# A change to a kernel

A Trainium2 kernel in Tile. Each change is traced through the code before it is run; then its result is given, and at the end why.

## The inputs

From the reference program:

~~~python
D_MODEL = 1024
BATCH = 1
SEQ = 1024
DEPTH = 1
CHUNK = 64
MIX_WIDTH = D_MODEL
POOL_WIDTH = D_MODEL // 2
POOL_GROUPS = 4
POOL_GROUP_DIM = POOL_WIDTH // POOL_GROUPS
POOL_WINDOWS = (2, 4, 8, 16)
GDN_WIDTH = MIX_WIDTH - POOL_WIDTH
GDN_HEADS = 4
GDN_HEAD_DIM = GDN_WIDTH // GDN_HEADS
CONV_WIDTH = 4
D_FF = 4 * D_MODEL
EPS = 1e-6
IN_WIDTH = POOL_WIDTH + 4 * GDN_WIDTH + 2 * GDN_HEADS
kernel_name = "hybrid_pool_gdn_trunk"
_drawn_inputs = setup_inputs
def setup_inputs(seed: int = 0) -> dict:
    key = jax.random.key(seed)
    ks = jax.random.split(key, 16)
    nrm = jax.random.normal
    H, Dh = GDN_HEADS, GDN_HEAD_DIM
    x = nrm(ks[0], (BATCH, SEQ, D_MODEL), jnp.float32)
    norm_mix = 1.0 + 0.02 * nrm(ks[1], (DEPTH, D_MODEL), jnp.float32)
    w_in = nrm(ks[2], (DEPTH, D_MODEL, IN_WIDTH), jnp.float32) * D_MODEL ** -0.5
    conv_w = nrm(ks[3], (DEPTH, CONV_WIDTH, 3 * GDN_WIDTH), jnp.float32) * CONV_WIDTH ** -0.5
    w_pool = nrm(ks[4], (DEPTH, POOL_GROUPS, POOL_GROUP_DIM, POOL_GROUP_DIM), jnp.float32) * POOL_GROUP_DIM ** -0.5
    pool_scale = 1.0 + 0.1 * nrm(ks[5], (DEPTH, POOL_WIDTH), jnp.float32)
    a_log = jnp.log(jax.random.uniform(ks[6], (DEPTH, H), jnp.float32, 1.0, 16.0))
    dt = jnp.exp(jax.random.uniform(ks[7], (DEPTH, H), jnp.float32, math.log(1e-3), math.log(1e-1)))
    dt_bias = dt + jnp.log(-jnp.expm1(-dt))
    gdn_norm = 1.0 + 0.02 * nrm(ks[8], (DEPTH, Dh), jnp.float32)
    w_out = nrm(ks[9], (DEPTH, MIX_WIDTH, D_MODEL), jnp.float32) * MIX_WIDTH ** -0.5
    norm_mlp = 1.0 + 0.02 * nrm(ks[10], (DEPTH, D_MODEL), jnp.float32)
    w_up = nrm(ks[11], (DEPTH, D_MODEL, D_FF), jnp.float32) * D_MODEL ** -0.5
    w_down = nrm(ks[12], (DEPTH, D_FF, D_MODEL), jnp.float32) * D_FF ** -0.5
    norm_final = 1.0 + 0.02 * nrm(ks[13], (D_MODEL,), jnp.float32)
    return {"x": x, "norm_mix": norm_mix, "w_in": w_in, "conv_w": conv_w, "w_pool": w_pool,
            "pool_scale": pool_scale, "a_log": a_log, "dt_bias": dt_bias, "gdn_norm": gdn_norm,
            "w_out": w_out, "norm_mlp": norm_mlp, "w_up": w_up, "w_down": w_down,
            "norm_final": norm_final}
def setup_inputs(seed=0):
    import zlib
    import numpy as np
    out = dict(_drawn_inputs(seed))
    spreads = {}
    factors = {'norm_mix': 3.284,
     'gdn_norm': 20.044,
     'norm_mlp': 11.431,
     'norm_final': 20.313,
     'pool_scale': 2.874}
    for name, (base, spread) in spreads.items():
        noise = np.random.default_rng([zlib.crc32(name.encode()), seed]).standard_normal(out[name].shape)
        drawn = base * np.exp(spread * noise) if base else spread * noise
        out[name] = __import__('jax').numpy.asarray(drawn.astype(out[name].dtype))
    for name, factor in factors.items():
        out[name] = (out[name] * factor).astype(out[name].dtype)
    return out
~~~

## The kernel

This version passes the check below.

~~~python
from contextlib import ExitStack
import concourse.bass as bass
import concourse.tile as tile
from concourse import mybir
from concourse._compat import with_exitstack
F32 = mybir.dt.float32
F32R = mybir.dt.float32r
F16 = mybir.dt.float16
AF = mybir.ActivationFunctionType
ALU = mybir.AluOpType
PSUM = bass.MemoryType.PSUM
P = 128
D = 1024
S = 1024
FF = 4096
KT = D // P
NT = S // P
NH = 4
HALF = 512
CH = HALF // P
EPS = 1e-6
@with_exitstack
def hybrid_trunk(ctx, tc, x, norm_mix, w_in, conv_w, w_pool, pool_scale, a_log, dt_bias,
                 gdn_norm, w_out, norm_mlp, w_up, w_down, norm_final, out):
    nc = tc.nc
    V, A, G, T = nc.vector, nc.scalar, nc.gpsimd, nc.tensor
    class Clocked:
        now = 0.0
        def matmul(self, out, lhsT, rhs, start, stop):
            n = 1
            for d in rhs.shape[1:]:
                n *= d
            rate = {F16: n, F32R: n if n >= 256 else 4 * n}.get(rhs.dtype, 4 * max(n, P))
            self.now += rate / 2400
            T0.matmul(out, lhsT, rhs, start=start, stop=stop)
        def transpose(self, out, in_, identity):
            self.now += 2 * P / 2400
            T0.transpose(out, in_, identity)
    T0, T = T, Clocked()
    ctx.enter_context(tc.manual_schedule(engines={mybir.EngineType.PE}))
    x2, out2 = x[0], out[0]
    w_in2, w_out2, w_up2, w_down2 = w_in[0], w_out[0], w_up[0], w_down[0]
    def opened(**kw):
        c = tc.tile_pool(**kw)
        return c, c.__enter__()
    def close(c):
        c.__exit__(None, None, None)
    const = ctx.enter_context(tc.tile_pool(name="const", bufs=1))
    ws = ctx.enter_context(tc.tile_pool(name="ws", bufs=2))
    big = ctx.enter_context(tc.tile_pool(name="big", bufs=9))
    psa = ctx.enter_context(tc.tile_pool(name="psa", bufs=2, space=PSUM))
    def acc_bank():
        return psa.tile([P, HALF], F32, name="acc", tag="acc")
    def big_tile(nm, shape, dt=F32):
        return big.tile([P] + shape, dt, name=nm, tag="big")
    xin = {}
    def load_x(i):
        xin[i] = []
        for j in range(2):
            t = big_tile("xin", [2, D])
            for e in range(2):
                r0 = (CH * i + 2 * j + e) * P
                nc.sync.dma_start(out=t[:, e, :], in_=x2[r0:r0 + P, :])
            xin[i].append(t)
    ident = const.tile([P, P], F32, name="ident")
    G.memset(ident, 1.0)
    G.affine_select(ident, ident, pattern=[[-1, P]], compare_op=ALU.is_equal, fill=0.0, base=0, channel_multiplier=1)
    mhalf = const.tile([P, 4], F32, name="mhalf")
    G.memset(mhalf, -0.5)
    gpc, gp = opened(name="gp", bufs=1, side="right")
    psgc, psg = opened(name="psg", bufs=6, space=PSUM)
    upc, upp = opened(name="up", bufs=1)
    cvc, cvp = opened(name="cv", bufs=2, side="right")
    def turned(nm, *srcs):
        n = sum(src.shape[0] for src in srcs)
        rows = cvp.tile([n, P], F32, name=f"r{nm}", tag="cy")
        r0 = 0
        for src in srcs:
            nc.sync.dma_start(out=rows[r0:r0 + src.shape[0]], in_=src)
            r0 += src.shape[0]
        return rows, const.tile([P, n], F32, name=nm)
    def turn_rows(rows, cols):
        n = cols.shape[-1]
        pc = work_bank()
        T.transpose(pc[:, :n], rows, ident[:n, :n])
        A.copy(cols, pc[:, :n])
    def work_bank():
        return psg.tile([P, HALF], F32, name="bank", tag="bank")
    load_x(0)
    nmix_rows, nmix = turned("nmix", norm_mix[0].rearrange("(k p) -> k p", p=P))
    turn_rows(nmix_rows, nmix)
    last = {}
    def split_w(src, shape, eng, hp=None, ht="wh", lt="wl", bufs=5, rp=None, rbufs=3):
        raw = (rp or ws).tile(shape, F32, name="raw", tag="raw", bufs=rbufs)
        last["load"] = nc.sync.dma_start(out=raw, in_=src)
        hp = hp or ws
        hi = hp.tile(shape, F32R, name=ht, tag=ht, bufs=bufs)
        lo = hp.tile(shape, F32R, name=lt, tag=lt, bufs=bufs)
        A.copy(hi, raw)
        eng.tensor_tensor(lo, raw, hi.bitcast(F32), op=ALU.subtract)
        return hi, lo
    def mm3(acc, wh, wl, mh, ml, first, last):
        T.matmul(acc, wh, mh, start=first, stop=False)
        T.matmul(acc, wh, ml, start=False, stop=False)
        T.matmul(acc, wl, mh, start=False, stop=last)
    def mm3_steps(acc, wh, wl, mh, ml, first, last):
        T.matmul(acc, wh, mh, start=first, stop=False)
        yield
        T.matmul(acc, wh, ml, start=False, stop=False)
        yield
        T.matmul(acc, wl, mh, start=False, stop=last)
        yield
    def rsqrt(s):
        n = s.shape[-1]
        last["rsqrt"] = G.tensor_tensor(s, s, mhalf[:, :n], op=ALU.pow)
    def rms_rstd(src, junk, st):
        A.activation(junk, src, AF.Square, accum_out=st)
        V.tensor_scalar(st, st, 1.0 / D, EPS, op0=ALU.mult, op1=ALU.add)
        rsqrt(st)
    def rms_tokens(src, xn):
        st = ws.tile([P, 1], F32, name="st", tag="st", bufs=4)
        rms_rstd(src, xn, st)
        V.tensor_scalar(xn, src, st, None, op0=ALU.mult)
    def turn(xs, k, pt, js=range(4)):
        for j in js:
            T.transpose(pt[:, j * P:(j + 1) * P], xs[j][:, k * P:(k + 1) * P], ident)
    def weigh(pt, k, hi, lo, nw):
        A.activation(hi, pt, AF.Copy, scale=nw[:, k:k + 1])
        last["lo"] = V.scalar_tensor_tensor(lo, pt, nw[:, k:k + 1], hi, op0=ALU.mult, op1=ALU.subtract)
    def u_part(i, q):
        return [upp.tile([P, 4, HALF], F32R, name=f"u{m}{i}", tag=f"u{m}", bufs=2) for m in "hl"]
    def norm_u(i):
        xs = []
        for j in range(2):
            xn = big_tile("xn", [2, D])
            for e in range(2):
                rms_tokens(xin[i][j][:, e, :], xn[:, e, :])
                xs.append(xn[:, e, :])
        return xs
    xs = norm_u(0)
    u = [([], []), ([], [])]
    banks = [acc_bank() if k < 2 else work_bank() for k in range(KT)]
    for j in range(4):
        for k in range(KT):
            turn(xs, k, banks[k], [j])
    for q in range(2):
        th, tl = u_part(0, q)
        for k in range(4):
            weigh(banks[4 * q + k], 4 * q + k, th[:, k, :], tl[:, k, :], nmix)
            u[0][0].append(th[:, k, :])
            u[0][1].append(tl[:, k, :])
    wv = w_in2.rearrange("(k p) c -> p k c", p=P)
    def in_weights(col, eng):
        return [split_w(wv[:, 2 * b:2 * b + 2, col:col + 256], [P, 2, 256], eng) for b in range(4)]
    first_weights = in_weights(512 + 512, G)
    ready = ExitStack()
    for what in ("load", "rsqrt", "lo"):
        ready.enter_context(tc.issue_after(last[what].ins))
    rows, cols = turned("cols", conv_w[0].rearrange("i (t p) -> (i t) p", p=P),
                        pool_scale[0].rearrange("(k p) -> k p", p=P), gdn_norm,
                        norm_mlp[0].rearrange("(k p) -> k p", p=P))
    pscale, gnorm, nmlp = cols[:, 48:52], const.tile([P, 1], F32, name="gnorm"), cols[:, 53:61]
    alog_b = const.tile([P, NH], F32, name="alog_b")
    dtb_b = const.tile([P, NH], F32, name="dtb_b")
    nc.sync.dma_start(out=alog_b, in_=a_log.broadcast_to([P, NH]))
    nc.sync.dma_start(out=dtb_b, in_=dt_bias.broadcast_to([P, NH]))
    wab_r = const.tile([P, KT, 8], F32, name="wab_r")
    nc.sync.dma_start(out=wab_r, in_=w_in2[:, 2560:2568].rearrange("(k p) c -> p k c", p=P))
    wab = const.tile([P, KT, 16], F32R, name="wab")
    V.tensor_copy(wab[:, :, 0:8], wab_r)
    V.tensor_tensor(wab[:, :, 8:16], wab_r, wab[:, :, 0:8], op=ALU.subtract)
    A.activation(alog_b, alog_b, AF.Exp)
    V.tensor_scalar(alog_b, alog_b, -1.0, None, op0=ALU.mult)
    low_t = cvp.tile([P, P], F32, name="low_t", tag="cy")
    G.memset(low_t, 1.0)
    G.affine_select(low_t, low_t, pattern=[[-1, P]], compare_op=ALU.is_gt, fill=0.0, base=0, channel_multiplier=1)
    u_r = const.tile([P, P], F32R, name="u_r")
    V.tensor_copy(u_r, low_t)
    ones_f = cvp.tile([P, P], F32, name="ones_f", tag="cy")
    G.memset(ones_f, 1.0)
    ones_r = const.tile([P, P], F32R, name="ones_r")
    V.tensor_copy(ones_r, ones_f)
    ones_c = const.tile([P, 1], F32, name="ones_c")
    G.memset(ones_c, 1.0)
    ident_h = const.tile([P, P], F16, name="ident_h")
    V.tensor_copy(ident_h, ident)
    upto = const.tile([P, P], F32, name="upto")
    V.tensor_tensor(upto, ones_f, low_t, op=ALU.subtract)
    upto_r = const.tile([P, P], F32R, name="upto_r")
    V.tensor_copy(upto_r, upto)
    lev = []
    for l in range(7):
        b = 1 << l
        m = const.tile([P, P], F16, name=f"lev{l}")
        nb = P // (2 * b)
        m3 = m.rearrange("p (n q) -> p n q", q=2 * b)
        G.memset(m3[:, :, 0:b], 0.0)
        G.memset(m3[:, :, b:2 * b], -1.0)
        G.affine_select(m3, m3, pattern=[[-2 * b, nb], [0, 2 * b]], compare_op=ALU.is_ge, fill=0.0, base=0,
                        channel_multiplier=1)
        G.affine_select(m3, m3, pattern=[[2 * b, nb], [0, 2 * b]], compare_op=ALU.is_gt, fill=0.0, base=b,
                        channel_multiplier=-1)
        lev.append(m)
    cnt_i = const.tile([P, 16], mybir.dt.int32, name="cnt_i")
    G.iota(cnt_i, pattern=[[1, 16]], base=1, channel_multiplier=0)
    rcnt = const.tile([P, 16], F32, name="rcnt")
    V.tensor_copy(rcnt, cnt_i)
    V.reciprocal(rcnt, rcnt)
    chalo = const.tile([P, 12, 3], F32, name="chalo")
    phalo = const.tile([P, NH, 16], F32, name="phalo")
    ready.close()
    flags, strands = {}, []
    def done(name, after=0.0):
        flags[name] = T.now + after
    def start(g):
        strands.append([g, T.now])
    def advance():
        for st in strands:
            if isinstance(st[1], str):
                if st[1] not in flags:
                    continue
                st[1] = flags[st[1]]
            if st[1] <= T.now:
                try:
                    r = next(st[0])
                    st[1] = r if isinstance(r, str) else T.now + r
                except StopIteration:
                    strands.remove(st)
                return True
        return False
    def run(dense):
        for r in dense:
            until = T.now + (r if isinstance(r, float) else 0.0)
            while T.now < until or isinstance(r, str) and not flags.get(r, T.now + 1) <= T.now:
                if not advance():
                    T.now += 0.1
            while advance():
                pass
    def finish():
        while strands:
            if not advance():
                T.now += 0.1
    sm = [P, CH, NH]
    def gates(i, hi, lo, res):
        def small(nm, dt=F32, keep=False):
            return const.tile(sm, dt, name=f"{nm}{i}" if keep else nm, tag=f"{nm}{i}" if keep else nm)
        pa = work_bank()
        for k in range(KT):
            T.matmul(pa[:16], wab[:, k, :], hi[k], start=(k == 0), stop=False)
            T.matmul(pa[:16], wab[:, k, :], lo[k], start=False, stop=(k == KT - 1))
        abT = cvp.tile([16, HALF], F32, name="abT", tag="cy")
        A.copy(abT, pa[:16])
        yield 1.5
        pa = work_bank()
        for c in range(CH):
            T.transpose(pa[:, c * 16:(c + 1) * 16], abT[:, c * P:(c + 1) * P], ident[:16, :16])
        ab2 = const.tile([P, CH, 16], F32, name="ab2", tag="ab2")
        A.copy(ab2, pa[:, :CH * 16].rearrange("p (c e) -> p c e", e=16))
        ab = const.tile([P, CH, 8], F32, name="ab", tag="ab")
        V.tensor_tensor(ab, ab2[:, :, 0:8], ab2[:, :, 8:16], op=ALU.add)
        ga, gr, ge, gu, gs = small("ga"), small("gr"), small("ge"), small("gu"), small("gs")
        g_hi, g_lo = small("g_hi", F32R, True), small("g_lo", F32R, True)
        beta, kds, egl, eg, neg = (small(nm, keep=True) for nm in ("beta", "kds", "egl", "eg", "neg"))
        V.tensor_tensor(ga, ab[:, :, 0:4], dtb_b.unsqueeze(1).broadcast_to(sm), op=ALU.add)
        V.tensor_scalar(gs, ga, -1.0, None, op0=ALU.mult)
        V.tensor_tensor(gs, ga, gs, op=ALU.max)
        A.activation(ge, gs, AF.Exp, scale=-1.0)
        V.tensor_scalar(gu, ge, 1.0, None, op0=ALU.add)
        V.tensor_scalar(gs, gu, -1.0, None, op0=ALU.add)
        V.tensor_tensor(gs, ge, gs, op=ALU.subtract)
        V.reciprocal(gr, gu)
        V.tensor_tensor(gs, gs, gr, op=ALU.mult)
        A.activation(gu, gu, AF.Ln)
        V.tensor_tensor(gu, gu, gs, op=ALU.add)
        V.tensor_scalar(ga, ga, 0.0, None, op0=ALU.max)
        V.tensor_tensor(ga, ga, gu, op=ALU.add)
        V.tensor_tensor(ga, ga, alog_b.unsqueeze(1).broadcast_to(sm), op=ALU.mult)
        V.tensor_copy(g_hi, ga)
        V.tensor_tensor(g_lo, ga, g_hi, op=ALU.subtract)
        A.activation(ge, ab[:, :, 4:8], AF.Exp, scale=-1.0)
        V.tensor_scalar(ge, ge, 1.0, None, op0=ALU.add)
        V.reciprocal(beta, ge)
        yield 6.0
        pg = work_bank()
        n = CH * NH
        for o, w in ((0, u_r), (n, ones_r), (2 * n, upto_r)):
            for first, g in ((True, g_hi), (False, g_lo)):
                T.matmul(pg[:, o:o + n], w, g.rearrange("p c h -> p (c h)"), start=first, stop=not first)
        A.activation(kds, pg[:, 0:n].rearrange("p (c h) -> p c h", h=NH), AF.Exp)
        V.tensor_tensor(kds, kds, beta, op=ALU.mult)
        A.activation(egl, pg[:, n:2 * n].rearrange("p (c h) -> p c h", h=NH), AF.Exp)
        A.activation(eg, pg[:, 2 * n:3 * n].rearrange("p (c h) -> p c h", h=NH), AF.Exp)
        V.tensor_scalar(neg, eg, -1.0, None, op0=ALU.mult)
        res[i] = g_hi, g_lo, beta, kds, egl, eg, neg
        done(f"gates{i}", 1.5)
    def conv_silu(i, acc, t, dst):
        cr = cvp.tile([P, 3 + HALF], F32, name="cr", tag="cr")
        if i == 0:
            V.memset(cr[:, 0:3], 0.0)
        else:
            V.tensor_copy(cr[:, 0:3], chalo[:, t, :])
        A.copy(cr[:, 3:], acc)
        if i == 0:
            V.tensor_copy(chalo[:, t, :], cr[:, HALF:HALF + 3])
        cy = cvp.tile([P, HALF], F32, name="cy", tag="cy")
        tap = [cols[:, e * 12 + t:e * 12 + t + 1] for e in range(4)]
        A.activation(cy, acc, AF.Copy, scale=tap[3])
        for e in range(3):
            V.scalar_tensor_tensor(cy, cr[:, e:e + HALF], tap[e], cy, op0=ALU.mult, op1=ALU.add)
        A.activation(dst, cy, AF.Tanh, scale=0.5)
        V.scalar_tensor_tensor(dst, dst, 1.0, cy, op0=ALU.add, op1=ALU.mult)
    def pool_group(i, acc, g, dst):
        w = 2 << g
        W = 16 + HALF
        pr = cvp.tile([P, W], F32, name="pr", tag="cr")
        if i == 0:
            V.memset(pr[:, 0:16], 0.0)
        else:
            V.tensor_copy(pr[:, 0:16], phalo[:, g, :])
        A.copy(pr[:, 16:], acc)
        if i == 0:
            V.tensor_copy(phalo[:, g, :], pr[:, HALF:HALF + 16])
        cur, n = pr, 1
        while n < w:
            nxt = cvp.tile([P, W], F32, name="nxt", tag="cy")
            V.tensor_copy(nxt[:, 0:n], cur[:, 0:n])
            V.tensor_tensor(nxt[:, n:], cur[:, n:], cur[:, :W - n], op=ALU.add)
            cur, n = nxt, 2 * n
        o = 16
        if i == 0:
            hd = const.tile([P, 16], F32, name="hd", tag="gr")
            V.tensor_scalar(hd, rcnt, 1.0 / w, None, op0=ALU.max)
            V.tensor_tensor(hd, hd, cur[:, 16:32], op=ALU.mult)
            V.tensor_tensor(pr[:, 16:32], hd, pr[:, 16:32], op=ALU.subtract)
            o = 32
        V.scalar_tensor_tensor(pr[:, o:], cur[:, o:], 1.0 / w, pr[:, o:], op0=ALU.mult, op1=ALU.subtract)
        wr = cvp.tile([P, P], F32, name="wr", tag="wr", bufs=1)
        nc.sync.dma_start(out=wr, in_=w_pool[0, g])
        wgh = cvp.tile([P, P], F32R, name="wgh", tag="wgh", bufs=1)
        wgl = cvp.tile([P, P], F32R, name="wgl", tag="wgl", bufs=1)
        V.tensor_copy(wgh, wr)
        V.tensor_tensor(wgl, wr, wgh, op=ALU.subtract)
        ph = cvp.tile([P, HALF], F32R, name="ph", tag="ph", bufs=1)
        pl = cvp.tile([P, HALF], F32R, name="pl", tag="pl", bufs=1)
        A.copy(ph, pr[:, 16:])
        V.tensor_tensor(pl, pr[:, 16:], ph, op=ALU.subtract)
        yield 8.0 + g
        pp = work_bank()
        mm3(pp, wgh, wgl, ph, pl, True, True)
        A.activation(dst, pp, AF.Copy, scale=pscale[:, g:g + 1])
        done(f"p{i}{g}", 1.5)
    qT, kT, vT, zT, pT = {}, {}, {}, {}, {}
    COL = {"q": (512, qT), "k": (1024, kT), "v": (1536, vT), "z": (2048, zT), "p": (0, pT)}
    def project(i, what, eng, between=None):
        c0, dst = COL[what]
        hi, lo = u[i]
        dst[i] = big_tile(f"{what}T", [NH, HALF])
        for j in range(2):
            if j and between:
                yield from between()
            col = c0 + 256 * j
            wt = first_weights if i == 0 and what == "k" and j == 0 else in_weights(col, eng)
            acc = [acc_bank(), acc_bank()]
            for q in range(2):
                if i == 1 and what == "k" and j == 0:
                    yield f"u1{q}"
                for t in range(2):
                    for k in range(4 * q, 4 * q + 4):
                        wh, wl = (m[:, k % 2, t * P:(t + 1) * P] for m in wt[k // 2])
                        yield from mm3_steps(acc[t], wh, wl, hi[k], lo[k], k == 0, k == KT - 1)
                    if q == 0:
                        continue
                    h = 2 * j + t
                    d = dst[i][:, h, :]
                    if what == "p":
                        start(pool_group(i, acc[t], h, d))
                    elif what == "z":
                        A.activation(d, acc[t], AF.Tanh, scale=0.5)
                        V.scalar_tensor_tensor(d, d, 1.0, acc[t], op0=ALU.add, op1=ALU.mult)
                    else:
                        conv_silu(i, acc[t], "qkv".index(what) * 4 + h, d)
                if i == 0 and what == "p" and j == 1:
                    done(f"u0{q}")
        done(f"{what}{i}", 6.0)
    SLACK = 2.0
    KHOP = 8.0
    gts = {}
    hs = [P, NH, P]
    def bc(m):
        return m.unsqueeze(1).broadcast_to(hs)
    def bcol(m):
        return m.unsqueeze(2).broadcast_to(hs)
    def flat(m):
        return m.rearrange("p h c -> p (h c)")
    def gt(nm, bufs=1, dt=F32, shape=hs, tag=None):
        return gp.tile(shape, dt, name=nm, tag=tag or nm, bufs=bufs)
    def bank():
        return work_bank().rearrange("p (h c) -> p h c", h=NH)
    def mm(acc, lhsT, rhs, start=True, stop=True):
        for h in range(NH):
            T.matmul(acc[:, h, :], lhsT[:, h, :], rhs[:, h, :], start=start, stop=stop)
    def tr(acc, src):
        for h in range(NH):
            T.transpose(acc[:, h, :], src[:, h, :], ident)
    def squares(src, acc):
        junk = gt("junk", dt=F16, shape=[P, P])
        for h in range(NH):
            A.activation(junk, src[:, h, :], AF.Square, accum_out=acc[:, h:h + 1])
    def of_half(m, c):
        return m[c // CH][:, :, (c % CH) * P:(c % CH + 1) * P]
    def prepare(c, r):
        g_hi, g_lo, beta, kds, egl, eg, neg = (m[:, c % CH, :] for m in gts[c // CH])
        rh, rl = gt("rh", dt=F32R), gt("rl", dt=F32R)
        for dst, gg in ((rh, g_hi), (rl, g_lo)):
            for h in range(NH):
                A.activation(dst[:, h, :], upto, AF.Copy, scale=gg[:, h:h + 1].bitcast(F32))
        yield 2.0 * SLACK
        pd, pk = bank(), bank()
        T.matmul(pd, u_r, flat(rh), start=True, stop=False)
        T.matmul(pd, u_r, flat(rl), start=False, stop=True)
        tr(pk, of_half(kT, c))
        dec = gt("dec")
        A.activation(dec, pd, AF.Exp)
        G.tensor_tensor(dec, dec, bc(upto), op=ALU.mult)
        ds = gt("ds", tag="rh")
        G.tensor_tensor(ds, dec, bc(ident), op=ALU.subtract)
        rk = gt("rk", 2, shape=[P, NH])
        squares(pk, rk)
        V.tensor_scalar(rk, rk, 4 * EPS, None, op0=ALU.add)
        rsqrt(rk)
        kn = gt("kn")
        V.tensor_tensor(kn, pk, bcol(rk), op=ALU.mult)
        yield KHOP
        if c > 1:
            yield f"scan{c - 2}"
        pn = bank()
        tr(pn, kn)
        knT = gt("knT", 2)
        A.copy(knT, pn)
        kd = gt("kd", 2)
        G.tensor_tensor(kd, kn, bcol(kds), op=ALU.mult)
        yield 1.2 * SLACK
        pm = bank()
        mm(pm, knT, knT)
        m = gt("m")
        for h in range(NH):
            V.scalar_tensor_tensor(m[:, h, :], pm[:, h, :], beta[:, h:h + 1], ds[:, h, :], op0=ALU.mult, op1=ALU.mult)
        m1, m2 = gt("m1", 2, F16), gt("m2", 2, F16)
        V.tensor_copy(m1, m)
        G.tensor_tensor(m2, m, m1, op=ALU.subtract)
        V.tensor_tensor(m1, m1, bc(ident_h), op=ALU.add)
        r.update(m1=m1, m2=m2, kd=kd, egl=egl, beta=beta, knT=knT, dec=dec, eg=eg, neg=neg)
        done(f"prepared{c}", 2.5 * SLACK)
    def query(c, r):
        qc = of_half(qT, c)
        sq = gt("sq")
        A.activation(sq, qc, AF.Square)
        yield 1.0 * SLACK
        pa, ps = bank(), work_bank()
        mm(pa, r["knT"], qc)
        for h in range(NH):
            T.matmul(ps[:, h:h + 1], sq[:, h, :], ones_c, start=True, stop=True)
        at = gt("at", 2)
        for h in range(NH):
            V.scalar_tensor_tensor(at[:, h, :], pa[:, h, :], r["beta"][:, h:h + 1], r["dec"][:, h, :], op0=ALU.mult,
                                   op1=ALU.mult)
        qe = gt("qe", 3, shape=[P, NH])
        V.tensor_scalar(qe, ps[:, 0:NH], 4 * EPS, EPS * P, op0=ALU.add, op1=ALU.mult)
        r.update(qe=qe, at=at)
        done(f"queried{c}")
    def invert(c, r):
        m1 = r["m1"]
        t, tt = gt("t", 3, F16), gt("tt", 3, F16)
        b0 = gt("bl", 2, F16)
        V.tensor_tensor(b0, m1, bc(lev[0]), op=ALU.mult)
        V.tensor_tensor(tt, b0, bc(ident_h), op=ALU.add)
        yield 1.0 * SLACK
        pt = bank()
        for h in range(NH):
            T.matmul(pt[:, h, :], tt[:, h, :], ident_h, start=True, stop=True)
        A.copy(t, pt)
        yield 0.9 * SLACK
        for l in range(1, 7):
            bl = gt("bl", 2, F16)
            G.tensor_tensor(bl, m1, bc(lev[l]), op=ALU.mult)
            px = bank()
            mm(px, bl, t)
            xx = gt("xx", dt=F16)
            V.tensor_tensor(xx, px, bc(ident), op=ALU.add)
            yield 1.0 * SLACK
            pt, ptt = bank(), bank()
            mm(pt, tt, xx)
            mm(ptt, xx, tt)
            t, tt = gt("t", 3, F16), gt("tt", 3, F16)
            A.copy(t, pt)
            A.copy(tt, ptt)
            if l < 6:
                yield 1.0 * SLACK
        r.update(t=t, tt=tt)
        done(f"inverted{c}", 1.0 * SLACK)
    def correct(c, r):
        m1, m2, t, tt = r["m1"], r["m2"], r["t"], r["tt"]
        pe = bank()
        for h in range(NH):
            T.matmul(pe[:, h, :], m1[:, h, :], t[:, h, :], start=True, stop=False)
            T.matmul(pe[:, h, :], m2[:, h, :], t[:, h, :], start=False, stop=True)
        ee = gt("ee", dt=F16)
        V.tensor_tensor(ee, bc(ident), pe, op=ALU.subtract)
        yield 1.0 * SLACK
        p1 = bank()
        mm(p1, ee, tt)
        hh = gt("hh", dt=F16)
        V.tensor_tensor(hh, p1, tt, op=ALU.add)
        yield 1.0 * SLACK
        yield f"scan{c - 1}" if c else "v0"
        if c == CH:
            yield "v1"
        p2, pv = bank(), bank()
        tr(pv, of_half(vT, c))
        mm(p2, ee, hh)
        ti = gt("ti")
        V.tensor_tensor(ti, p2, tt, op=ALU.add)
        v = gt("v")
        A.activation(v, pv, AF.Copy, scale=0.5)
        r.update(v=v, ti=ti)
        done(f"corrected{c}", 1.0 * SLACK)
    state = [None]
    def scan(c, r):
        old = state[0]
        w = r["v"]
        if old is not None:
            pw = bank()
            mm(pw, r["knT"], old)
            w = gt("w")
            for h in range(NH):
                V.scalar_tensor_tensor(w[:, h, :], pw[:, h, :], r["neg"][:, h:h + 1], r["v"][:, h, :], op0=ALU.mult,
                                       op1=ALU.add)
            yield 1.2 * SLACK
        py = bank()
        mm(py, r["ti"], w)
        y = gt("y")
        A.copy(y, py)
        yield 1.0 * SLACK
        if c < NT - 1:
            pst = bank()
            mm(pst, r["kd"], y)
            new = gt("s", 2)
            if old is None:
                V.tensor_copy(new, pst)
            else:
                for h in range(NH):
                    V.scalar_tensor_tensor(new[:, h, :], old[:, h, :], r["egl"][:, h:h + 1], pst[:, h, :], op0=ALU.mult,
                                           op1=ALU.add)
            state[0] = new
        po = bank()
        mm(po, r["at"], y)
        if old is not None:
            pq, on = bank(), gt("on", tag="w")
            mm(pq, of_half(qT, c), old)
            A.copy(on, po)
            for h in range(NH):
                V.scalar_tensor_tensor(on[:, h, :], pq[:, h, :], r["eg"][:, h:h + 1], on[:, h, :], op0=ALU.mult,
                                       op1=ALU.add)
            po = on
        so = gt("so", shape=[P, NH])
        squares(po, so)
        V.scalar_tensor_tensor(so, so, 1.0 / P, r["qe"], op0=ALU.mult, op1=ALU.add)
        rsqrt(so)
        on = po if old is not None else gt("on", tag="w")
        V.tensor_tensor(on, po, bcol(so), op=ALU.mult)
        done(f"scan{c}", 1.0)
        yield 4.0 * SLACK
        pt = bank()
        tr(pt, on)
        A.activation(of_half(qT, c), pt, AF.Copy, scale=gnorm)
        done(f"o{c}", 1.5)
    made = [{} for _ in range(NT)]
    def prepares():
        for c in range(NT):
            if c % CH == 0:
                yield f"k{c // CH}"
                yield f"gates{c // CH}"
            if c:
                yield f"queried{c - 1}"
            yield from prepare(c, made[c])
    def queries():
        for c in range(NT):
            yield f"prepared{c}"
            if c % CH == 0:
                yield f"q{c // CH}"
            yield from query(c, made[c])
    def inverts():
        for c in range(NT):
            yield f"prepared{c}"
            yield from invert(c, made[c])
    def corrects():
        for c in range(NT):
            yield f"inverted{c}"
            yield from correct(c, made[c])
    def scans():
        for c in range(NT):
            yield f"corrected{c}"
            yield f"queried{c}"
            yield from scan(c, made[c])
    def second_u(xs):
        for q in range(2):
            yield f"u0{q}"
            th, tl = u_part(1, q)
            for k in range(4):
                pt = work_bank()
                turn(xs, 4 * q + k, pt)
                weigh(pt, 4 * q + k, th[:, k, :], tl[:, k, :], nmix)
                u[1][0].append(th[:, k, :])
                u[1][1].append(tl[:, k, :])
                yield 0.5
            done(f"u1{q}", 1.0)
    wov = w_out2.rearrange("(k p) n -> p k n", p=P)
    ht, pools = [], {}
    def load_h(i):
        for j in range(2):
            t = big_tile("h", [2, D])
            for e in range(2):
                r0 = (CH * i + 2 * j + e) * P
                nc.sync.dma_start(out=t[:, e, :], in_=x2[r0:r0 + P, :])
            ht.extend([t[:, 0, :], t[:, 1, :]])
    def wout_weights(n, ks):
        return [split_w(wov[:, k, n * HALF:(n + 1) * HALF], [P, HALF], V,
                        *((pools["wo"], "woh", "wol", 4) if k >= 4 else ())) for k in ks]
    def gate_out(t):
        i, cs = t // CH, (t % CH) * P
        o = qT[i][:, :, cs:cs + P]
        G.tensor_tensor(o, o, zT[i][:, :, cs:cs + P], op=ALU.mult)
    def out_split(t):
        i, cs = t // CH, (t % CH) * P
        mh = pools["mo"].tile([P, KT, P], F32R, name="mh", tag="mh")
        ml = pools["mo"].tile([P, KT, P], F32R, name="ml", tag="ml")
        for o, src in ((0, pT), (4, qT)):
            A.copy(mh[:, o:o + 4, :], src[i][:, :, cs:cs + P])
            V.tensor_tensor(ml[:, o:o + 4, :], src[i][:, :, cs:cs + P], mh[:, o:o + 4, :], op=ALU.subtract)
        return mh, ml
    def out_proj(t, n, wt, bank, parts=None):
        mh, ml = parts or out_split(t)
        acc = bank()
        for k in range(KT):
            wh, wl = wt[k]
            yield from mm3_steps(acc, mh[:, k, :], ml[:, k, :], wh, wl, k == 0, k == KT - 1)
        hsl = ht[t][:, n * HALF:(n + 1) * HALF]
        V.tensor_tensor(hsl, acc, hsl, op=ALU.add)
    def gated(ts):
        for t in ts:
            yield f"o{t}"
            gate_out(t)
            yield 1.0
            done(f"g{t}", 0.5)
    wt = {}
    def late_cols():
        yield 4.0
        turn_rows(rows, cols)
        V.tensor_scalar(gnorm, cols[:, 52:53], 0.5, None, op0=ALU.mult)
    def conv_done():
        for g in range(NH):
            yield f"p1{g}"
        close(cvc)
        pools["moc"], pools["mo"] = opened(name="mo", bufs=2, side="right")
        start(gated(range(CH)))
    def dense():
        start(late_cols())
        yield from project(0, "k", G)
        start(gates(0, *u[0], gts))
        for strand in (scans, corrects, inverts, prepares, queries):
            start(strand())
        yield from project(0, "q", V)
        yield from project(0, "v", V)
        load_x(1)
        yield from project(0, "z", V)
        start(second_u(norm_u(1)))
        yield from project(0, "p", V)
        yield from project(1, "k", G)
        start(gates(1, *u[1], gts))
        yield from project(1, "q", G)
        yield from project(1, "v", G)
        yield from project(1, "p", G)
        yield from project(1, "z", G, conv_done)
        yield "g0"
        parts = out_split(0)
        wt[0] = wout_weights(0, range(4))
        close(upc)
        pools["woc"], pools["wo"] = opened(name="wo", bufs=2)
        wt[0] += wout_weights(0, range(4, KT))
        load_h(0)
        for n in range(2):
            if n:
                wt[1] = wout_weights(1, range(KT))
            for t in range(CH):
                if not n:
                    yield f"g{t}"
                yield from out_proj(t, n, wt[n], acc_bank, parts)
                parts = None
        load_h(1)
        start(gated(range(CH, NT - 1)))
        for t in range(CH, NT - 1):
            yield f"g{t}"
            yield from out_proj(t, 1, wt[1], acc_bank)
    def norm_v(i, j):
        xn = big_tile("xn2", [2, D])
        for e in range(2):
            rms_tokens(ht[CH * i + 2 * j + e], xn[:, e, :])
        return [xn[:, 0, :], xn[:, 1, :]]
    run(dense())
    xs = norm_v(0, 0) + norm_v(0, 1)
    finish()
    gate_out(NT - 1)
    close(pools["moc"])
    close(gpc)
    pools["moc"], pools["mo"] = opened(name="mo2", bufs=2)
    parts = out_split(NT - 1)
    u2c, u2p = opened(name="u2", bufs=1, side="right")
    w2c, w2p = opened(name="w2", bufs=4, side="right")
    vh, vl = ([u2p.tile([P, KT, HALF], F32R, name=f"v{m}0")] for m in "hl")
    def turn_v(i, xs):
        for k in range(KT):
            pt = acc_bank() if k < 2 else work_bank()
            turn(xs, k, pt)
            weigh(pt, k, vh[i][:, k, :], vl[i][:, k, :], nmlp)
    def whole(g):
        for _ in g:
            pass
    turn_v(0, xs)
    whole(out_proj(NT - 1, 1, wt[1], acc_bank, parts))
    wt[0] = [split_w(wov[:, k, :HALF], [P, HALF], V, *((w2p, "w2h", "w2l") if k >= 4 else (None, "wh", "wl")), 4 + (k < 4),
                     w2p, KT) for k in range(KT)]
    whole(out_proj(4, 0, wt[0], work_bank))
    whole(out_proj(5, 0, wt[0], work_bank))
    ys = norm_v(1, 0)
    whole(out_proj(6, 0, wt[0], work_bank))
    whole(out_proj(7, 0, wt[0], work_bank))
    ys += norm_v(1, 1)
    close(pools["moc"])
    close(pools["woc"])
    close(w2c)
    u3c, u3p = opened(name="u3", bufs=1, side="right")
    for m, v in (("h", vh), ("l", vl)):
        v.append(u3p.tile([P, KT, HALF], F32R, name=f"v{m}1"))
    mpc, mp = opened(name="mp", bufs=2)
    nfin = mp.tile([P, D], F32, name="nfin", tag="nfin", bufs=1)
    nc.sync.dma_start(out=nfin, in_=norm_final.rearrange("(o n) -> o n", o=1).broadcast_to([P, D]))
    wuv = w_up2.rearrange("(k p) f -> p k f", p=P)
    NG = FF // 256
    def up_tile(wt, f, halves=(0, 1), hf=None):
        hf = hf or big_tile("hf", [2, S], F32R)
        for i in halves:
            acc = work_bank()
            for k in range(KT):
                wh, wl = (m[:, k % 2, f * P:(f + 1) * P] for m in wt[k // 2])
                mm3(acc, wh, wl, vh[i][:, k, :], vl[i][:, k, :], k == 0, k == KT - 1)
            sl = slice(i * HALF, (i + 1) * HALF)
            r = mp.tile([P, HALF], F32, name="r", tag="r")
            A.activation(r, acc, AF.Relu)
            V.tensor_tensor(r, r, r, op=ALU.mult)
            A.copy(hf[:, 0, sl], r)
            V.tensor_tensor(hf[:, 1, sl], r, hf[:, 0, sl], op=ALU.subtract)
        return hf
    def down(wd, hf, last):
        for t in range(NT):
            ts = slice(t * P, (t + 1) * P)
            if last:
                st = ws.tile([P, 2], F32, name="st", tag="st", bufs=4)
                o = big_tile("o", [D])
            for n in range(2):
                ns = slice(n * HALF, (n + 1) * HALF)
                acc = work_bank()
                for f in range(2):
                    mm3(acc, hf[f][:, 0, ts], hf[f][:, 1, ts], *wd[f][n], f == 0, f == 1)
                hsl = ht[t][:, ns]
                V.tensor_tensor(hsl, acc, hsl, op=ALU.add)
                if last:
                    A.activation(acc, hsl, AF.Square, scale=1.0 / 32, accum_out=st[:, n:n + 1])
                    (V if n else G).tensor_tensor(o[:, ns], hsl, nfin[:, ns], op=ALU.mult)
            if last:
                V.scalar_tensor_tensor(st[:, 0:1], st[:, 0:1], EPS, st[:, 1:2], op0=ALU.add, op1=ALU.add)
                rsqrt(st[:, 0:1])
                V.tensor_scalar(o[:, :HALF], o[:, :HALF], st[:, 0:1], None, op0=ALU.mult)
                nc.sync.dma_start(out=out2[ts, :HALF], in_=o[:, :HALF])
                A.activation(o[:, HALF:], o[:, HALF:], AF.Copy, scale=st[:, 0:1])
                nc.sync.dma_start(out=out2[ts, HALF:], in_=o[:, HALF:])
    def up_weights(g):
        return [split_w(wuv[:, 2 * b:2 * b + 2, g * 256:(g + 1) * 256], [P, 2, 256], V,
                        *((mp, "wuh", "wul", 6) if g else ())) for b in range(4)]
    pend, wu = None, up_weights(0)
    for g in range(NG):
        if pend is None:
            hf = [up_tile(wu, f, (0,)) for f in range(2)]
            turn_v(1, ys)
            for f in range(2):
                up_tile(wu, f, (1,), hf[f])
        else:
            hf = [up_tile(wu, 0)]
            down(*pend, False)
            hf.append(up_tile(wu, 1))
        if g < NG - 1:
            wu = up_weights(g + 1)
        wd = [[split_w(w_down2[(2 * g + f) * P:(2 * g + f + 1) * P, n * HALF:(n + 1) * HALF], [P, HALF], V)
               for n in range(2)] for f in range(2)]
        pend = (wd, hf)
    down(*pend, True)
    close(mpc)
    close(u3c)
    close(u2c)
    close(psgc)
_INS = ['x', 'norm_mix', 'w_in', 'conv_w', 'w_pool', 'pool_scale', 'a_log', 'dt_bias', 'gdn_norm',
        'w_out', 'norm_mlp', 'w_up', 'w_down', 'norm_final']
_OUTS = [((1, 1024, 1024), 'float32')]
def kernel(**inputs):
    import numpy as _np
    import concourse.bacc as _bacc
    import concourse.tile as _tile
    from concourse import mybir as _mybir
    from concourse.bass_utils import run_bass_kernel_spmd as _run
    nc = _bacc.Bacc("TRN2", target_bir_lowering=False, num_devices=1)
    arrays, args = {}, []
    for name in _INS:
        a = _np.ascontiguousarray(inputs[name])
        arrays[f"in_{name}_dram"] = a
        args.append(nc.dram_tensor(f"in_{name}_dram", a.shape, _mybir.dt.from_np(a.dtype), kind="ExternalInput").ap())
    for i, (shape, dtype) in enumerate(_OUTS):
        dt = _mybir.dt.from_np(_np.dtype(dtype))
        args.append(nc.dram_tensor(f"out_{i}_dram", shape, dt, kind="ExternalOutput").ap())
    with _tile.TileContext(nc, schedule_with_timeline_sim=True) as tc:
        hybrid_trunk(tc, *args)
    r = _run(nc, [arrays], core_ids=[0])
    got = tuple(r.results[0][f"out_{i}_dram"] for i in range(len(_OUTS)))
    return got[0]
~~~

## The check

Each version is built for the chip and then run in the instruction-level simulator with its race detector on. The run must end, and the outputs must be finite and agree with the reference within bounds. A version can fail by a data race, a semaphore race, a deadlock, NaN or inf, wrong values, a read of memory that it has not written, or a refusal by the build. The simulator fills memory that was never written with NaN and refuses most reads of bytes that still belong to an earlier tile. Tile gives a tile its slot at its first write; tiles of one tag take their slots in the order in which the code first writes them, while other ready work may be reordered; a deadlock over slots is found when the kernel is built. The race detector takes semaphore waits and drains, with what follows from them, as order. Queue order serves between TensorE's matmuls and transposes, except in the row-tile case below; on another engine it does not order a compute instruction's write after an earlier compute instruction's read, whatever the distance. It also counts as data races, when nothing orders them, two engines on one PSUM bank and 32-partition quadrant, reads included; two matmuls from different row tiles of one tiling mode into one bank and quadrant; and two Pool instructions in which different Q7 cores both read or both write the same 16 partitions, the cores being counted from each operand's start partition. A wait on an engine's compute instruction covers its earlier compute instructions. Most reads of SBUF or PSUM bytes last written under another tensor's name are refused, padding included.

## Change 1, to the kernel above

~~~diff
--- before.py
+++ after.py
@@ -54,14 +54,13 @@
     def big_tile(nm, shape, dt=F32):
         return big.tile([P] + shape, dt, name=nm, tag="big")
     xin = {}
-    def load_x(i):
-        xin[i] = []
-        for j in range(2):
-            t = big_tile("xin", [2, D])
-            for e in range(2):
-                r0 = (CH * i + 2 * j + e) * P
-                nc.sync.dma_start(out=t[:, e, :], in_=x2[r0:r0 + P, :])
-            xin[i].append(t)
+    last = {}
+    def load_x(i, j):
+        t = big_tile("xin", [2, D])
+        for e in range(2):
+            r0 = (CH * i + 2 * j + e) * P
+            last["load"] = nc.sync.dma_start(out=t[:, e, :], in_=x2[r0:r0 + P, :])
+        xin[i, j] = t
     ident = const.tile([P, P], F32, name="ident")
     G.memset(ident, 1.0)
     G.affine_select(ident, ident, pattern=[[-1, P]], compare_op=ALU.is_equal, fill=0.0, base=0, channel_multiplier=1)
@@ -86,10 +85,9 @@
         A.copy(cols, pc[:, :n])
     def work_bank():
         return psg.tile([P, HALF], F32, name="bank", tag="bank")
-    load_x(0)
+    load_x(0, 0)
     nmix_rows, nmix = turned("nmix", norm_mix[0].rearrange("(k p) -> k p", p=P))
     turn_rows(nmix_rows, nmix)
-    last = {}
     def split_w(src, shape, eng, hp=None, ht="wh", lt="wl", bufs=5, rp=None, rbufs=3):
         raw = (rp or ws).tile(shape, F32, name="raw", tag="raw", bufs=rbufs)
         last["load"] = nc.sync.dma_start(out=raw, in_=src)
@@ -121,38 +119,51 @@
         st = ws.tile([P, 1], F32, name="st", tag="st", bufs=4)
         rms_rstd(src, xn, st)
         V.tensor_scalar(xn, src, st, None, op0=ALU.mult)
-    def turn(xs, k, pt, js=range(4)):
-        for j in js:
-            T.transpose(pt[:, j * P:(j + 1) * P], xs[j][:, k * P:(k + 1) * P], ident)
+    def turn(xs, k, pt):
+        for j, xn in enumerate(xs):
+            T.transpose(pt[:, j * P:(j + 1) * P], xn[:, k * P:(k + 1) * P], ident)
     def weigh(pt, k, hi, lo, nw):
         A.activation(hi, pt, AF.Copy, scale=nw[:, k:k + 1])
         last["lo"] = V.scalar_tensor_tensor(lo, pt, nw[:, k:k + 1], hi, op0=ALU.mult, op1=ALU.subtract)
     def u_part(i, q):
         return [upp.tile([P, 4, HALF], F32R, name=f"u{m}{i}", tag=f"u{m}", bufs=2) for m in "hl"]
-    def norm_u(i):
-        xs = []
-        for j in range(2):
-            xn = big_tile("xn", [2, D])
-            for e in range(2):
-                rms_tokens(xin[i][j][:, e, :], xn[:, e, :])
-                xs.append(xn[:, e, :])
-        return xs
-    xs = norm_u(0)
-    u = [([], []), ([], [])]
-    banks = [acc_bank() if k < 2 else work_bank() for k in range(KT)]
-    for j in range(4):
-        for k in range(KT):
-            turn(xs, k, banks[k], [j])
-    for q in range(2):
-        th, tl = u_part(0, q)
-        for k in range(4):
-            weigh(banks[4 * q + k], 4 * q + k, th[:, k, :], tl[:, k, :], nmix)
-            u[0][0].append(th[:, k, :])
-            u[0][1].append(tl[:, k, :])
+    def norm_u(i, j):
+        xn = big_tile("xn", [2, D])
+        for e in range(2):
+            rms_tokens(xin[i, j][:, e, :], xn[:, e, :])
+        return [xn[:, 0, :], xn[:, 1, :]]
     wv = w_in2.rearrange("(k p) c -> p k c", p=P)
     def in_weights(col, eng):
         return [split_w(wv[:, 2 * b:2 * b + 2, col:col + 256], [P, 2, 256], eng) for b in range(4)]
+    u = [([], []), ([], [])]
+    parts = [u_part(0, q) for q in range(2)]
+    for th, tl in parts:
+        for k in range(4):
+            u[0][0].append(th[:, k, :])
+            u[0][1].append(tl[:, k, :])
+    def some_tokens(xs, j):
+        banks = [work_bank().rearrange("p (k c) -> p k c", k=2) for _ in range(4)]
+        for e in range(2):
+            for k in range(KT):
+                T.transpose(banks[k // 2][:, k % 2, e * P:(e + 1) * P], xs[e][:, k * P:(k + 1) * P], ident)
+        for k in range(KT):
+            weigh(banks[k // 2][:, k % 2, :], k, u[0][0][k][:, 256 * j:256 * j + 256],
+                  u[0][1][k][:, 256 * j:256 * j + 256], nmix)
+    def first_products(j, t, ks):
+        cs = slice(256 * j, 256 * j + 256)
+        for k in ks:
+            wh, wl = (m[:, k % 2, t * P:(t + 1) * P] for m in first_weights[k // 2])
+            mm3(first_acc[t][:, cs], wh, wl, u[0][0][k][:, cs], u[0][1][k][:, cs], k == 0, k == KT - 1)
+    first_acc = [acc_bank(), acc_bank()]
+    xs = norm_u(0, 0)
     first_weights = in_weights(512 + 512, G)
+    load_x(0, 1)
+    some_tokens(xs, 0)
+    xs = norm_u(0, 1)
+    for t, q in ((0, 0), (1, 0), (0, 1)):
+        first_products(0, t, range(4 * q, 4 * q + 4))
+    some_tokens(xs, 1)
+    first_products(0, 1, range(4, KT))
     ready = ExitStack()
     for what in ("load", "rsqrt", "lo"):
         ready.enter_context(tc.issue_after(last[what].ins))
@@ -359,13 +370,19 @@
             if j and between:
                 yield from between()
             col = c0 + 256 * j
-            wt = first_weights if i == 0 and what == "k" and j == 0 else in_weights(col, eng)
-            acc = [acc_bank(), acc_bank()]
+            first = i == 0 and what == "k" and j == 0
+            if not first:
+                wt = in_weights(col, eng)
+            acc = first_acc if first else [acc_bank(), acc_bank()]
             for q in range(2):
                 if i == 1 and what == "k" and j == 0:
                     yield f"u1{q}"
                 for t in range(2):
                     for k in range(4 * q, 4 * q + 4):
+                        if first:
+                            first_products(1, t, [k])
+                            yield
+                            continue
                         wh, wl = (m[:, k % 2, t * P:(t + 1) * P] for m in wt[k // 2])
                         yield from mm3_steps(acc[t], wh, wl, hi[k], lo[k], k == 0, k == KT - 1)
                     if q == 0:
@@ -671,9 +688,10 @@
             start(strand())
         yield from project(0, "q", V)
         yield from project(0, "v", V)
-        load_x(1)
+        for j in range(2):
+            load_x(1, j)
         yield from project(0, "z", V)
-        start(second_u(norm_u(1)))
+        start(second_u(norm_u(1, 0) + norm_u(1, 1)))
         yield from project(0, "p", V)
         yield from project(1, "k", G)
         start(gates(1, *u[1], gts))
~~~

### Trace

**Step 1. The hunks in order.**
- `load_x(i, j)` loads one `[P, 2, D]` tile (tag `big`). `xin` is keyed by pair. `last` moves up and `load_x` now writes `last["load"]`.
- The call becomes `load_x(0, 0)`, and the old `last = {}` goes.
- `turn` loses `js`, and `norm_u(i, j)` normalises one half.
- `some_tokens` packs two k-tiles into one `bank` slot. `first_products` puts 256-column products into `first_acc` (tag `acc`). The `u` parts are filled by column halves.
- `project` for (0, "k", j=0) now runs only `first_products(1, t, [k])`, one yield per k.
- `dense` calls `load_x(1, j)` and `norm_u(1, 0) + norm_u(1, 1)`.

**Step 2. Names and keys.** `load_x` uses `last`, which is defined two lines above it. `norm_u(1, 0) + norm_u(1, 1)` yields four `[P, D]` slices, which is what `turn(xs, 4 * q + k, pt)` in `second_u` enumerates, and `turn_v` also passes four. No remaining caller passes `js`. In `project`, `wt` is unset when `first` is true, but the `continue` precedes its use. These close.

**Step 3. Slots of `big`.** First writes run xin(0,0), xn(0,0), xin(0,1), xn(0,1), kT, qT, vT, xin(1,0), xin(1,1): nine. zT then needs a slot whose tile is finished, and xin(0,0) is finished once `norm_u(0, 0)` is done. This closes.

**Step 4. Do the `psg` banks hang?** `nmix` takes one bank, `some_tokens(·, 0)` takes four, and `some_tokens(·, 1)` takes four out of six slots. The second set waits for `weigh` of the first, which needs only transposes already ahead on PE, plus `nmix`. `first_products(0, ...)` stands between them on PE and needs `first_weights`. Those need DMA, `A.copy` and a GpSimd subtract, none of which depends on the second set. No cycle appears.

**Step 5. Do A and V collide in a packed bank?** `weigh` for k=1 reads columns 256:512 of the bank on ScalarE, while `weigh` for k=0 reads columns 0:256 on VectorE. The Trainium skill's PSUM page counts read against read in one bank and quadrant as a collision. Both are accesses to one PSUM tile, and Tile serializes any same-bank pair of two engines within a tensor. That closes it.

**Step 6. Do the `start` flags lose a partial sum?** For t=0, columns 0:256 receive k=0..3, then k=4..7. For t=1 they receive k=0..3, then k=4..7 after `some_tokens(xs, 1)`. Both halves finish before `project` begins. `first_products(1, t, [0])` then has `start=True` in columns 256:512, which clears the bits of the whole bank, but the PSUM page says that bits are cleared and not data. Nothing accumulates on 0:256 afterwards, so the sums stand. This closes.

**Step 7. Are all u columns written before they are read?** j=0 writes 0:256 of all eight k and j=1 writes 256:512. The products read only the half already produced, and `gates(0, *u[0], gts)` starts after both. This closes.

**Step 8. Does the shorter first block upset the clocked schedule?** `Clocked.now` decides where the strands are traced, and the first block has lost half its columns. The question is which strand the first block relied on. `dense` begins with `start(late_cols())`, and `late_cols` is `yield 4.0` followed by `turn_rows(rows, cols)`. This is the only writer of `cols`. `conv_silu` reads `cols[:, e * 12 + t:e * 12 + t + 1]` as its `tap` operands.

Let s be `T.now` at the start.
- One `first_products(1, t, [k])` is three matmuls with an F32R rhs of 256 columns. The rate is n = 256, so each costs 256/2400 = 0.1067 and a step costs 0.32.
- After the first yield T.now = s + 0.32. `advance` takes `late_cols` for the first time and receives 4.0, so its time becomes s + 4.32.
- The steps run q0 t0 (1 to 4), q0 t1 (5 to 8), q1 t0 (9 to 12), q1 t1 (13 to 16).
- After step 12, T.now = s + 3.84. `advance` tests `st[1] <= T.now`, that is 4.32 <= 3.84, which is false, so `late_cols` stays suspended.
- The generator resumes. `if q == 0: continue` does not fire, so `conv_silu(0, acc[0], 4, ...)` is traced now.
- `late_cols` would run after step 14, at s + 4.48.

The earlier code took twelve k-steps of 3 × 512/2400 = 0.64, so T.now was about s + 7.68 before the first `conv_silu`. Its first yield was at s + 0.21, giving a resume time of s + 4.21, so `cols` was written first.

**Step 9. Does anything else write `cols`, or move the clock?** `turned("cols", ...)` only loads `rows` and returns `const.tile([P, n], ...)` without writing it. `gnorm`, `pscale` and `nmlp` are views or later products. The yields of `first` are bare `yield`, so `run` adds no 0.1 increments. No other strand exists until `project(0, "k", G)` ends, since `gates` and the scans start after it, so no other matmul advances the clock. `project` has no yield on a flag for `cols`.

The first read is therefore `A.activation(cy, acc, AF.Copy, scale=tap[3])` with column 36 + 4 = 40 of `cols`, traced before `A.copy(cols, pc[:, :n])`. Tile tracks dependences in traced order: this read has no earlier write to wait for, and the later write would be ordered after it. The three further taps, columns 4, 16 and 28, are in the same position. The second head's `conv_silu` follows step 16, after `late_cols`, and is sound.

**Step 10. Remaining places.** The `ready` edges name a sync DMA, a GpSimd pow and a VectorE op, each still traced before the block. `acc` has two slots, both held by `first_acc` until `conv_silu` reads them, and j=1 then takes them in turn. Nothing there fails earlier.

**Step 11. Weighing.** The accumulation, bank and slot questions close. One fault stands and does not depend on timing at run time: the first head's convolution uses `cols` before any instruction has written it. The bytes have no writer, and the tile gains its slot only at its later first write. The forecast is a read of never-written memory. NaN in the output, or a refusal by the builder over a tile without a slot, are less likely forms of the same fault.

Verdict before the run: it reads memory that it has not written, or goes out of bounds (chance of passing: 4 in 100).

### Result

The version read memory that it had not written, or went out of bounds.

~~~text
RuntimeError: Attempt to read data for sbuf tensor cols_275 (id: 35) accessed memory that's uninitialized
~~~

## Trying a fix

Steps 8 and 9 found this fault. The message's `cols_275` is the tile `cols`; id 35 is its own number. The resume at s + 4.32 must come before the first `conv_silu` at s + 3.84, so the delay in `late_cols` has to shrink with the shortened block.

~~~diff
--- before.py
+++ after.py
@@ -672,5 +672,5 @@
     wt = {}
     def late_cols():
-        yield 4.0
+        yield 2.0
         turn_rows(rows, cols)
         V.tensor_scalar(gnorm, cols[:, 52:53], 0.5, None, op0=ALU.mult)
~~~

`late_cols` now resumes at s + 2.32, hence after step 8 at s + 2.56, four steps before the first `conv_silu`, so every tap has a writer. Its bank is the tenth on six slots and waits only for earlier `weigh` reads. The transpose needs only `rows` and `ident`, and frees the `cy` slot for `ones_f`. Left over is a hidden fault in the split accumulation or the shifted clock, which seems unlikely. Chance of passing: 85 in 100.

The patched version passed the check.

The run confirms the cause: with the shorter delay the read of `cols` has a writer before it in the trace. It passed in the simulator, and the patched version was not run on a chip. The patch cures the fault and keeps the change: Tile now makes the readers of `cols` wait for its writer, and four products stand between the transpose and the first `conv_silu`. In the forecast, "step 8" means the eighth product. The order still rests on a hand-set delay, which a flag would replace.

## Why change 1 failed

Tile draws dependences in the order of tracing: a read waits only for a write already traced. In the passing kernel the 512-column steps brought the clock past the resume time of `late_cols` before the first `conv_silu`, and nothing else protected its taps. A chip would be harmed too, because nothing makes the activation wait for `A.copy(cols, pc[:, :n])`, so it would use whatever bytes lay there.

The trace in hindsight. Step 8 decided it, with step 9 confirming that `late_cols` is the sole writer and that no other strand moves the clock. Recounted, 0.32, 3.84, 4.32, 4.48, 7.68 and columns 40, 4, 16, 28 all agree with the code. Step 2 miscounts a line, as `last = {}` stands directly above `def load_x`. The result settles the doubt of step 11: the fault appeared as an uninitialized read in the simulator, not as a build refusal. The patched version, which differs only in the delay, also bears out that the banks, slots and split accumulation of steps 3 to 7 pass the check.

To carry over. When a change shortens, moves or removes matmuls in a kernel whose clock counts matmul time to place side strands, recompute when each delayed strand resumes and confirm that its writes are still traced before their first reader.
